# A change to a kernel

A Trainium2 kernel in raw Bass. Each change is traced through the code before it is run; then its result is given, and at the end why.

## The inputs

From the reference program:

~~~python
D_MODEL = 1024
BATCH = 1
SEQ = 256
DEPTH = 1
D_FF = 2816
F_GROUPS = 4
F_GROUP_CH = 128
F_WIDTH = F_GROUPS * F_GROUP_CH
DA_HEADS = 4
DA_HEAD_DIM = 64
DA_V_DIM = 2 * DA_HEAD_DIM
QK_WIDTH = DA_HEADS * 2 * DA_HEAD_DIM
V_WIDTH = DA_HEADS * DA_V_DIM
GATE_WIDTH = 2 * D_MODEL
IN_WIDTH = F_WIDTH + 2 * QK_WIDTH + V_WIDTH + GATE_WIDTH
REL_BUCKETS = 32
REL_MAX_DIST = 128
Q_BLOCK = 128
NORM_EPS = 1e-6
SUBLN_EPS = 1e-5
DEPTH_2 = 2
CHUNK = 64
N_A_LAYERS = DEPTH_2 // 2
N_B_LAYERS = DEPTH_2 - N_A_LAYERS
A_WIDTH = 2 * D_MODEL
A_GROUP_LEN = 128
A_HEAD_CH = 128
A_HEADS = A_WIDTH // A_HEAD_CH
B_HEAD_DIM = 64
B_HEADS = D_MODEL // B_HEAD_DIM
B_WIDTH = B_HEADS * B_HEAD_DIM
B_PREV_CHUNKS = 8
B_BAND = (B_PREV_CHUNKS + 1) * CHUNK
B_LEFT_PAD = B_PREV_CHUNKS * CHUNK
REL_CLIP = 256
N_REL = 2 * REL_CLIP + 1
EPS = 1e-6
NEG_INF = -1e30
_drawn_inputs = setup_inputs
def setup_inputs(seed=0):
    out = dict(first_inputs(seed))
    for name, value in second_inputs(seed + 1).items():
        if name != "x":
            out[name + "_2"] = value
    return out
def setup_inputs(seed=0):
    import zlib
    import numpy as np
    out = dict(_drawn_inputs(seed))
    spreads = {}
    factors = {'ffn1_norm': 4.879,
     'mix_norm': 2.947,
     'lambda_k1': 8.0,
     'lambda_q2': 8.0,
     'subln_g': 7.006,
     'ffn2_norm': 6.946,
     'a_norm_g_2': 3.753,
     'a_ln_g_2': 8.0,
     'a_ln_b_2': 8.0,
     'kv_norm_g_2': 8.0,
     'b_norm_g_2': 8.0,
     'final_norm_g_2': 2.843}
    for name, (base, spread) in spreads.items():
        noise = np.random.default_rng([zlib.crc32(name.encode()), seed]).standard_normal(out[name].shape)
        drawn = base * np.exp(spread * noise) if base else spread * noise
        out[name] = __import__('jax').numpy.asarray(drawn.astype(out[name].dtype))
    for name, factor in factors.items():
        out[name] = (out[name] * factor).astype(out[name].dtype)
    return out
~~~

## The kernel

This version passes the check below. Parts that the changes do not touch are left out, as marked.

~~~python
from contextlib import ExitStack
import numpy as np
import concourse.bass as bass
from concourse import mybir
from concourse.alu_op_type import AluOpType as ALU
P = 128
TOK = 256
NT = TOK // P
D = 1024
KD = D // P
BC = 256
FF = 2816
NF = FF // BC
# ... lines 14 to 43 left out
NTH = {b: n for n, b in enumerate(BLOCKS)}
NB = len(BLOCKS)
NRAW, NHL = 4, 4
# ... lines 47 to 55 left out
RS_COL = {("norm", g, t): (32 + 2 * g + t, 1) for g in (0, 1) for t in range(NT)}
RS_COL |= {("head", 0): (74, 4), ("head", 1): (74, 4)}
RS_COL |= {("norm", 2, t): (36 + t, 1) for t in range(NT)} | {("pair", t): (38 + 2 * t, 2) for t in range(NT)}
RS_COL |= {("ln",): (72, 2)}
RS_COL |= {("norm", g, t): (32 + 2 * g + t, 1) for g in (5, 7) for t in range(NT)}
RS_ORDER = list(RS_COL)
GAINS = ["ffn1_norm", "mix_norm", "ffn2_norm", "final_norm", "a_norm_g_2", "kv_norm_g_2", "b_norm_g_2",
         "final_norm_g_2"]
def rows_done(g, t, half=1):
    return 2 * UNITS.index((g, t)) + half + 1
def squares_done(g, t):
    return 2 * [u for u in UNITS if u[0] != 6].index((g, t)) + 2
SEMS = {
    "hi": "hi parts of weight blocks", "lo": "lo parts of weight blocks", "used": "weight blocks multiplied",
    "x_in0": "x of token tile 0 loaded", "x_in1": "x of token tile 1 loaded",
# ... lines 71 to 77 stand in the diff
    "silu": "first gate (bank G) -> SA", "act_b": "second gate (bank U) -> SB", "h": "h in SBUF",
    "warm": "tables loaded ahead", "hh": "hi part of h", "hl": "lo part of h", "hT": "h of token-major blocks transposed",
    "yab_f": "Fourier half of a yab block multiplied", "gated_f": "Fourier branch gated", "gated_o": "attention branch gated",
    "bias_pos": "positions, bucket table and steps loaded", "bias_rel": "steps of bias_prepare",
    "bias_sign": "ScalarE's signs of key - query - step", "bias_prod": "its products of them with head 3's rises",
    "bias_dve": "VectorE's sums (3 heads a step)", "bias_acc": "GpSimd's additions for head 3",
    "bias_out": "heads 0 and 1 -> SBUF",
    "lam": "VectorE's steps of lambda", "lam_act": "exponentials of lambda",
    "m_q": "Q -> SBUF", "m_k": "K -> SBUF", "m_v": "V -> SBUF", "m_uf": "Fourier input -> SBUF",
    "m_s": "score banks", "m_add": "bias added", "m_max": "row maxima", "m_neg": "negated maxima",
    "m_exp": "exponentials", "m_rcp": "1 / row sums", "m_c2": "lambda / row sum", "m_t2": "second softmax scaled",
    "m_attn": "attention rows", "m_pT_ps": "attention transposed", "m_pT": "and in SBUF", "m_pv": "attention * V",
    "m_on": "o -> SBUF", "m_sq": "o squared", "m_ssq": "sums of o squared", "m_onn": "o normalised (4 a step)",
    "m_oT": "o transposed", "m_oT_hi": "its hi part", "m_oT_lo": "its lo part",
    "m_t1_ps": "channel DFT", "m_t1a": "token tile 0 of it in SBUF", "m_t1b": "token tile 1",
    "m_ft_ps": "token DFT", "m_ft_hi": "its hi part", "m_ft_lo": "its lo part",
    "a_xg": "half rows of X times the final norm's gain", "a_pair": "steps of the two norms' variances",
    "a_v": "v after gelu", "a_bn": "its statistics by 256", "a_mv": "its mean and variance (a token tile each)",
    "a_mu": "its negated mean", "a_zero": "W_s^T masked part",
    "a_par0": "LayerNorm parameters loaded, even blocks", "a_par1": "odd blocks", "a_ws": "W_s loaded", "a_wt_ps": "W_s transposed",
    "a_wt": "and in SBUF (2 parts)", "a_vg": "(v - mean) * gain (2 tiles)", "a_vs": "v after LayerNorm (2 tiles)",
# ... lines 99 to 105 left out
def build(nc, T, out):
# ... lines 107 to 109 left out
    with ctx:
        KB = 1024
        cursor = [-(-nc.sbuf_base // 64) * 64]
        def at(name, cols, dt, offset):
# ... lines 114 to 118 left out
        def sb(name, cols, dt=f32):
            return at(name, cols, dt, region(4 * cols))
        RAW = [sb(f"raw{s}", KD * BC) for s in range(NRAW)]
        HI = [sb(f"hi{s}", KD * BC, f32r) for s in range(NHL)]
        LO = [sb(f"lo{s}", KD * BC, f32r) for s in range(NHL)]
        X = sb("residual", NT * D)
        XN = sb("xn", NT * D)
# ... lines 126 to 128 left out
        GAIN = [sb("gain0", D), sb("gain1", D)]
# ... lines 130 to 132 left out
        IDENT = sb("ident", P)
        ST = sb("stats", 112)
# ... lines 135 to 144 left out
        UF = at("ufT", 512, f32, a0 + 16 * KB)
# ... lines 146 to 159 left out
        WS = at("ws", 2 * P, f32, a0 + 6 * KB)
# ... lines 161 to 165 left out
        PTB = at("probsT", 4 * 3 * P, f32, a0 + 16 * KB)
# ... lines 167 to 170 left out
        G, U, M, R = [ctx.enter_context(nc.psum_tensor(n, [P, 512], f32)) for n in ("pG", "pU", "pM", "pR")]
        ACC = [ctx.enter_context(nc.psum_tensor(f"pAcc{i}", [P, 512], f32)) for i in range(4)]
        XBANK, XBANK_M, XBANK_B = (G, U, M, R), (G, U, R, ACC[0]), (ACC[2], ACC[3], R, ACC[0])
        S = {n: ctx.enter_context(nc.semaphore("s_" + n)) for n in SEMS}
# ... lines 175 to 193 left out
        def load_block(sp, n):
            ph, kind, i = BLOCKS[n]
            s = n % NRAW
            if n >= NRAW:
                sp.wait_ge(S["lo"], n - NRAW + 1)
            if kind == "yab":
                dst = v3(RAW[s][:, :], KD)
                sp.dma_start(dst[:, 0:4, :], cols_of(T["w_fourier_out"][0], i)).then_inc(full[s], 16)
                sp.dma_start(dst[:, 4:8, :], cols_of(T["w_attn_out"][0], i)).then_inc(full[s], 16)
            elif (ph, kind) in ROWS:
                dst = RAW[s][:, :].rearrange("p (r c) -> p r c", r=2)
                sp.dma_start(dst, rows_of(ROWS[ph, kind], i)).then_inc(full[s], 16)
            else:
                w, j = COLS[ph, kind]
                sp.dma_start(v3(RAW[s][:, :], KD), cols_of(w, j + i)).then_inc(full[s], 16)
        def hi(act, n):
            if n < NB:
                act.wait_ge(full[n % NRAW], LANDED[n])
                if n >= NHL:
                    act.wait_ge(S["used"], n - NHL + 1)
                act.activation(HI[n % NHL][:, :], RAW[n % NRAW][:, :], ACT.Copy).then_inc(S["hi"], 1)
# ... lines 215 to 226 left out
        def load_gain(sp, n):
            w = T[GAINS[n]]
            w = w if len(w.shape) == 1 else w[0]
            if n > 1:
                sp.wait_ge(S["xn"], rows_done(n - 2, 1))
            sp.dma_start(GAIN[n % 2][:, :], w.partition_broadcast(P)).then_inc(S[f"gain{n % 2}"], 16)
        def to_features(pe, n, bank, x, k0=0, nk=KD, half_way=0):
            wh, wl = v3(HI[n % NHL][:, :], KD), v3(LO[n % NHL][:, :], KD)
            for f in range(2):
                o = bank[:, f * TOK:(f + 1) * TOK]
                for k in range(nk):
                    if half_way and f == 0 and k == nk // 2:
                        pe.wait_ge(S["xt_lo"], half_way)
                    xh, xl = (v3(x[c][:, :], nk)[:, k, :] for c in range(2))
# ... lines 241 to 243 left out
                    end = pe.matmul(o, wl[:, k0 + k, f * P:(f + 1) * P], xh, start=False, stop=(k == nk - 1))
            return end
        def to_tokens(pe, n, bank, x, tiles=range(NT), half_way=0, ks=range(KD)):
            wh, wl = v3(HI[n % NHL][:, :], KD), v3(LO[n % NHL][:, :], KD)
            for t in tiles:
                o = bank[:, t * BC:(t + 1) * BC]
                for k in ks:
                    if half_way and k == KD // 2:
                        pe.wait_ge(S["xt_lo"], half_way)
                    xh, xl = (v3(x[c][:, :], KD)[:, k, t * P:(t + 1) * P] for c in range(2))
                    pe.matmul(o, xh, wh[:, k, :], start=(k == 0), stop=False)
                    pe.matmul(o, xh, wl[:, k, :], start=False, stop=False)
                    end = pe.matmul(o, xl, wh[:, k, :], start=False, stop=(k == KD - 1))
            return end
        CONTRACT = {"ffn1": "down", "gates": "wout", "ffn2": "down", "gmlp": "aout", "chunk": "bout"}
        COUNT = {"ffn1": NF, "gates": 4, "ffn2": NF, "gmlp": 8, "chunk": 4}
        def h_parts(ph, i):
            if ph == "chunk":
                return HH2[i % 2], HL2[i % 2]
            return (HH_LAST, HL_LAST) if i == COUNT[ph] - 1 else (HH, HL)
        def contract_part(pe, ph, i, t, halves=(0, 1)):
            n = NTH[ph, CONTRACT[ph], i]
            wh, wl = (w[n % NHL][:, :].rearrange("p (r c) -> p r c", r=2) for w in (HI, LO))
            xh, xl = h_parts(ph, i)
            for r in range(2):
                hh, hl = (h[:, r * TOK + t * P:r * TOK + (t + 1) * P] for h in (xh, xl))
                for m, (a, w) in enumerate(((hh, wh), (hh, wl), (hl, wh))):
# ... lines 271 to 276 stand in the diff
            pe.wait_ge(S["hl"], H0[ph] + i + 1)
        def contract(pe, ph, i):
            contract_ready(pe, ph, i)
            contract_part(pe, ph, i, 0)
            contract_part(pe, ph, i, 1).then_inc(S["used"], 1)
        def contract_last(pe, ph, q=None):
            a, b = COUNT[ph] - 2, COUNT[ph] - 1
            contract_ready(pe, ph, a)
            contract_part(pe, ph, a, 0)
            contract_ready(pe, ph, b)
            contract_part(pe, ph, b, 0, (0,)).then_inc(S["acc_end"], 1)
            contract_part(pe, ph, b, 0, (1,)).then_inc(S["acc_end"], 1)
            contract_part(pe, ph, a, 1).then_inc(S["used"], 1)
            contract_part(pe, ph, b, 1, (0,)).then_inc(S["acc_end"], 1)
            if q is not None:
                transposes(pe, q, 0)
            contract_part(pe, ph, b, 1, (1,)).then_inc(S["used"], 1)
        def xt_bank(q, b):
            return (XBANK_B if q == 5 else XBANK_M if q in (1, 4) else XBANK)[b]
        def transposes(pe, q, t):
            g = q if q < 3 else q + 1
            for half in range(2):
                b = 2 * t + half
                pe.wait_ge(S["xn"], rows_done(g, t, half))
                for k in range(4):
                    c = t * D + (4 * half + k) * P
                    end = pe.transpose(xt_bank(q, b)[:, k * P:(k + 1) * P], XN[:, c:c + P], IDENT[:, :])
                end.then_inc(S["xt_ps"], 1)
        def pe_ffn(pe, ph, q, after=None):
            for i in range(NF):
# ... lines 307 to 311 left out
                if i == 0 and ph == "ffn1":
                    pe.wait_ge(S["xt_lo"], 4 * q + 3)
                    to_features(pe, n, G, XT, half_way=4 * q + 4).then_inc(S["used"], 1)
                    pe.wait_ge(S["lo"], n + 2)
                    to_features(pe, n + 1, U, XT).then_inc(S["used"], 1)
                elif i == 0:
                    pe.wait_ge(S["silu"], H0[ph])
                    pe.wait_ge(S["xt_lo"], 4 * q + 1)
# ... lines 320 to 324 left out
                    pe.wait_ge(S["xt_lo"], 4 * q + 3)
                    to_tokens(pe, n, G, XT, (1,), half_way=4 * q + 4).then_inc(S["used"], 1)
                    to_tokens(pe, n + 1, U, XT, (1,)).then_inc(S["used"], 1)
                else:
                    pe.wait_ge(S["silu"], H0[ph] + i)
                    to_features(pe, n, G, XT).then_inc(S["used"], 1)
                    pe.wait_ge(S["lo"], n + 2)
                    pe.wait_ge(S["h"], H0[ph] + i)
                    if i == 1 and ph != "ffn1":
                        for r in range(2):
                            for t in range(NT):
                                end = pe.transpose(M[:, r * TOK + t * P:r * TOK + (t + 1) * P],
                                                   H[:, t * BC + r * P:t * BC + (r + 1) * P], IDENT[:, :])
                        end.then_inc(S["hT"], 1)
                    to_features(pe, n + 1, U, XT).then_inc(S["used"], 1)
# ... lines 340 to 342 left out
        def m_scores(pe, j):
# ... lines 344 to 349 left out
            for h in range(2):
                for s in range(2):
                    r = slice(s * DH, (s + 1) * DH)
                    for qt in range(NT):
                        end = pe.matmul(ACC[2 * h + s][:, qt * TOK:(qt + 1) * TOK],
                                        QT1[r, h * TOK + qt * P:h * TOK + (qt + 1) * P],
                                        KT1[r, h * TOK:(h + 1) * TOK], start=True, stop=True)
                    end.then_inc(S["m_s"], 1)
        def m_dft1(pe, j):
# ... lines 359 to 361 left out
            for t, bank in enumerate((M, R)):
                for g in range(2):
                    end = pe.matmul(bank[:, g * 256:(g + 1) * 256], UF[:, g * TOK + t * P:g * TOK + (t + 1) * P],
                                    CC[:, :], start=True, stop=True)
            end.then_inc(S["m_t1_ps"], 1)
        def m_dft2(pe, j):
            pe.wait_ge(S["m_t1a"], j + 1)
            pe.wait_ge(S["m_t1b"], j + 1)
            for g in range(2):
                for n in range(4):
                    t, c = n // 2, n % 2
                    end = pe.matmul(R[:, g * TOK:(g + 1) * TOK],
                                    (SA, SB)[t][:, g * 256 + c * P:g * 256 + (c + 1) * P],
                                    CS[:, (2 * t + c) * TOK:(2 * t + c + 1) * TOK], start=(n == 0), stop=(n == 3))
            end.then_inc(S["m_ft_ps"], 1)
        def m_pT(pe, j):
            for h in range(2):
                pe.wait_ge(S["m_attn"], 4 * j + 2 * h + 2)
                for qt in range(NT):
                    for kt in range(2):
                        end = pe.transpose(ACC[h][:, kt * TOK + qt * P:kt * TOK + (qt + 1) * P],
                                           XN[:, (2 * h + qt) * 512 + kt * P:(2 * h + qt) * 512 + (kt + 1) * P],
                                           IDENT[:, :])
                end.then_inc(S["m_pT_ps"], 1)
        PVB, OTB = (U, ACC[2]), (ACC[3], ACC[3])
        def m_pv(pe, j):
            pe.wait_ge(S["m_pT"], 2 * j + 2)
            pe.wait_ge(S["m_k"], 2)
            for qt in range(NT):
                for h in range(2):
                    for kt in range(2):
                        end = pe.matmul(PVB[j][:, (2 * qt + h) * P:(2 * qt + h + 1) * P],
# ... lines 394 to 396 left out
        def m_oT(pe, j):
# ... lines 398 to 400 left out
            for qt in range(NT):
                for h in range(2):
                    end = pe.transpose(OTB[j][:, h * TOK + qt * P:h * TOK + (qt + 1) * P],
# ... lines 404 to 482 left out
        def pe_gmlp(pe):
# ... lines 484 to 504 left out
            def w_s_transposed(i):
# ... lines 506 to 508 left out
                for h in range(2):
                    end = pe.transpose(R[:, h * P:(h + 1) * P], WS[:, h * P:(h + 1) * P], IDENT[:, :])
                end.then_inc(S["a_wt_ps"], 1)
            def mix(i):
# ... lines 513 to 516 left out
                for h in range(2):
                    for g in range(NT):
                        end = pe.matmul(M[:, h * TOK + g * P:h * TOK + (g + 1) * P],
# ... lines 520 to 542 left out
        def b_scores(pe, i):
# ... lines 544 to 556 left out
            tile1(G, 1, 2).then_inc(S["b_s"], 1)
# ... lines 558 to 561 left out
            tile1(U, 1, 3).then_inc(S["b_s"], 1)
            tile0(2).then_inc(S["b_s"], 1)
        def b_pT(pe, i):
            pe.wait_ge(S["b_p"], 2 * (i + 1))
            for bank in PT_ORDER[i]:
                if bank is R:
                    for h in range(4):
                        end = pe.transpose(R[:, h * P:(h + 1) * P], XN[:, D + h * P:D + (h + 1) * P], IDENT[:, :])
                else:
# ... lines 571 to 574 left out
                    for c in range(2):
                        h = c + 2 * (bank is U)
                        for kt in range(2):
                            end = pe.transpose(bank[:, (2 * c + kt) * P:(2 * c + kt + 1) * P],
                                               XN[:, h * TOK + kt * P:h * TOK + (kt + 1) * P], IDENT[:, :])
                end.then_inc(S["b_pT_ps"], 1)
        def b_pv(pe, i):
# ... lines 582 to 585 left out
            for h in range(4):
                o = PVB2[i][(h % 2) * DH:(h % 2 + 1) * DH, (h // 2) * TOK:(h // 2 + 1) * TOK]
                pe.matmul(o, v[:, h * DH:(h + 1) * DH], PTB[:, 3 * h * P:(3 * h + 2) * P], start=True, stop=False,
                          skip_group_check=True)
                end = pe.matmul(o[:, P:TOK], v[:, BC + h * DH:BC + (h + 1) * DH], PTB[:, (3 * h + 2) * P:(3 * h + 3) * P],
                                start=False, stop=True, skip_group_check=True)
            end.then_inc(S["b_pv"], 1)
        def pe_chunk(pe):
            def project(kind, i, bank, x):
                n = NTH["chunk", kind, i]
                pe.wait_ge(S["lo"], n + 1)
                (to_tokens if kind == "v" else to_features)(pe, n, bank, x).then_inc(S["used"], 1)
            n = NTH["chunk", "v", 0]
            pe.wait_ge(S["lo"], n + 1)
            pe.wait_ge(S["xt_lo"], 16 + 1)
# ... lines 601 to 605 left out
            pe.wait_ge(S["xt_lo"], 16 + 3)
            to_tokens(pe, n, M, XK, (1,), half_way=16 + 4).then_inc(S["used"], 1)
            to_tokens(pe, n + 1, ACC[1], XK, (1,)).then_inc(S["used"], 1)
# ... lines 609 to 611 left out
            pe.wait_ge(S["xt_lo"], 24)
# ... lines 613 to 640 left out
            project("k", 3, G, XK)
# ... lines 642 to 645 left out
            project("q", 3, U, XT)
# ... lines 647 to 652 left out
            b_pT(pe, 3)
            contract_ready(pe, "chunk", 2)
            contract_part(pe, "chunk", 2, 0)
            pe.wait_ge(S["b_sz"], 4)
            b_pv(pe, 3)
            contract_part(pe, "chunk", 2, 1).then_inc(S["used"], 1)
            contract_ready(pe, "chunk", 3)
# ... lines 660 to 666 stand in the diff
            act.activation(SA[:, :] if (t, c) == (1, 0) else XN[:, half_row(t, c)], X[:, half_row(t, c)], ACT.Square,
                           scale=D ** -0.5,
                           accum_out=ST[:, 4 * g + 2 * t + c:4 * g + 2 * t + c + 1]).then_inc(S["ssq"], 1)
        def variance(dve, g, t):
            dve.wait_ge(S["ssq"], squares_done(g, t))
            c = RS_COL["norm", g, t][0]
            k = 4 * g + 2 * t
            dve.tensor_scalar(ST[:, c:c + 1], ST[:, k:k + 1], ST[:, k + 1:k + 2], 1e-6, ALU.add,
                              ALU.add).then_inc(S["var"], 1)
        def power(pool, what):
            c, w = RS_COL[what]
            pool.wait_ge(S["var"], RS_ORDER.index(what) + 1)
            pool.tensor_tensor(ST[:, c:c + w], ST[:, c:c + w], HALF[:, 0:w], ALU.pow).then_inc(S["rsqrt"], 1)
        def rows(dve, g, t, dst, rstd_of=None):
            what = ("norm", g if rstd_of is None else rstd_of, t)
            c = RS_COL[what][0]
            dve.wait_ge(S["rsqrt"], RS_ORDER.index(what) + 1)
            dve.wait_ge(S[f"gain{g % 2}"], 16 * (g // 2 + 1))
            for n in range(2):
                dve.scalar_tensor_tensor(out=dst[:, half_row(t, n)], in0=X[:, half_row(t, n)], scalar=ST[:, c:c + 1],
                                         in1=GAIN[g % 2][:, n * 512:(n + 1) * 512], op0=ALU.mult,
                                         op1=ALU.mult).then_inc(S["xn"], 1)
        def add_acc(dve, t, c, scale):
            dve.scalar_tensor_tensor(out=X[:, half_row(t, c)], in0=ACC[2 * t + c][:, :], scalar=scale,
                                     in1=X[:, half_row(t, c)], op0=ALU.mult, op1=ALU.add).then_inc(S["res"], 1)
        def xt_dst(x, b):
            t, half = b // 2, b % 2
            return v3(x[:, :], KD)[:, 4 * half:4 * half + 4, t * P:(t + 1) * P]
        def xt_hi(act, q, x, b):
            act.wait_ge(S["xt_ps"], 4 * q + b + 1)
            act.activation(xt_dst(x[0], b), v3(xt_bank(q, b)[:, :], 4), ACT.Copy).then_inc(S["xt_hi"], 1)
        def xt_lo(dve, q, x, b):
            dve.wait_ge(S["xt_hi"], 4 * q + b + 1)
            dve.tensor_tensor(xt_dst(x[1], b), v3(xt_bank(q, b)[:, :], 4), xt_dst(x[0], b).bitcast(f32),
                              ALU.subtract).then_inc(S["xt_lo"], 1)
        def h_hi(act, ph, i):
            if ph == "chunk":
                if i > 1:
                    act.wait_ge(S["used"], NTH[ph, CONTRACT[ph], i - 2] + 1)
            elif 0 < i < COUNT[ph] - 1:
                act.wait_ge(S["used"], NTH[ph, CONTRACT[ph], i - 1] + 1)
            if (ph, i) == ("ffn2", 0):
                act.wait_ge(S["hT"], 1)
                act.activation(HH[:, :], M[:, :], ACT.Copy).then_inc(S["hh"], 1)
# ... lines 711 to 725 stand in the diff
                for c in range(2):
                    act.wait_ge(S["res"], 4 * r + 2 * t + c + 1)
                    square(act, g, t, c)
                hi(act, n + 2 + t)
                xt_hi(act, q, x, 2 * t)
                xt_hi(act, q, x, 2 * t + 1)
        def act_ffn(act, ph):
            for i in range(NF):
# ... lines 734 to 740 left out
                act.activation(SA[:, :], G[:, :], ACT.Silu).then_inc(S["silu"], 1)
# ... lines 742 to 761 left out
        def m_softmax_act(act, j):
            for b in range(4):
                act.wait_ge(S["m_neg"], 2 * j + b // 2 + 1)
                for s in range(2):
                    o = XN[:, b * 512 + s * TOK:b * 512 + (s + 1) * TOK]
                    act.activation(o, o, ACT.Exp, bias=ST[:, 80 + 2 * b + s:81 + 2 * b + s],
                                   accum_out=ST[:, 88 + 2 * b + s:89 + 2 * b + s]).then_inc(S["m_exp"], 1)
        def t1_act(act, n):
            act.wait_ge(S["m_t1_ps"], n)
            act.activation(SA[:, :], M[:, :], ACT.Copy).then_inc(S["m_t1a"], 1)
            act.activation(SB[:, :], R[:, :], ACT.Copy).then_inc(S["m_t1b"], 1)
        def m_pT_act(act, j):
# ... lines 774 to 776 left out
            act.activation(PT1[0][:, :], ACC[0][:, :], ACT.Copy).then_inc(S["m_pT"], 1)
            act.wait_ge(S["m_pT_ps"], 2 * j + 2)
            act.activation(PT1[1][:, :], ACC[1][:, :], ACT.Copy).then_inc(S["m_pT"], 1)
        def ft_act(act, j):
            act.wait_ge(S["m_ft_ps"], j + 1)
            act.activation(FT[0][:, 2 * j * TOK:2 * (j + 1) * TOK], R[:, :], ACT.Copy).then_inc(S["m_ft_hi"], 1)
        def oT_act(act, j):
            act.wait_ge(S["m_oT"], j + 1)
            act.activation(OT[0][:, 2 * j * TOK:2 * (j + 1) * TOK], OTB[j][:, :], ACT.Copy).then_inc(S["m_oT_hi"], 1)
        def m_q_act(act, j):
# ... lines 787 to 789 left out
            act.activation(QT1[:, :], G[:, :], ACT.Copy, scale=DH ** -0.5).then_inc(S["m_q"], 1)
        def m_k_act(act, j):
            act.wait_ge(S["used"], NTH["mixin", "k", j] + 1)
            act.activation(KT1[:, :], U[:, :], ACT.Copy).then_inc(S["m_k"], 1)
        def m_v_act(act, j):
            act.wait_ge(S["used"], NTH["mixin", "v", j] + 1)
            act.activation(V1[j][:, :], (M, ACC[1])[j][:, :], ACT.Copy).then_inc(S["m_v"], 1)
        def m_uf_act(act, j):
# ... lines 798 to 800 left out
            act.activation(UF[:, :], R[:, :], ACT.Copy).then_inc(S["m_uf"], 1)
# ... lines 802 to 827 left out
        def act_gates(act):
            n = NTH["gates", "ga", 0]
            def gate_a(i):
                act.wait_ge(S["used"], NTH["gates", "ga", i] + 1)
                act.wait_ge(S["h"], H0["gates"] + i)
                act.activation(SA[:, :], G[:, :], ACT.Sigmoid).then_inc(S["silu"], 1)
            def gate_b(i):
                act.wait_ge(S["used"], NTH["gates", "gb", i] + 1)
                act.wait_ge(S["h"], H0["gates"] + i)
                act.activation(SB[:, :], U[:, :], ACT.Sigmoid).then_inc(S["act_b"], 1)
# ... lines 838 to 871 left out
        def act_pair(act, n):
            hi(act, n + 1)
            def square_to(m, src, k):
                if m > 1:
                    act.wait_ge(S["ssq"], 12 + m - 1)
                act.activation((SA, SB)[m % 2][:, :], src, ACT.Square, scale=D ** -0.5,
                               accum_out=ST[:, k:k + 1]).then_inc(S["ssq"], 1)
# ... lines 879 to 923 left out
        def act_chunk(act):
            n = NTH["chunk", "v", 0]
            def v(i):
# ... lines 927 to 929 left out
                act.activation(V2[i % 3][:, :], (M, ACC[1], M, M)[i][:, :], ACT.Copy).then_inc(S["b_v"], 1)
            def k(i):
# ... lines 932 to 936 left out
                act.activation(KT2[:, :], G[:, :], ACT.Copy).then_inc(S["b_k"], 1)
            def q(i):
# ... lines 939 to 941 left out
                act.activation(QT2, U[:, :], ACT.Copy, scale=DH ** -0.5).then_inc(S["b_q"], 1)
# ... lines 943 to 947 left out
            def exps(i):
                for c in range(8):
# ... lines 950 to 953 left out
                    act.activation(o, o, ACT.Exp, bias=ST[:, 80 + c:81 + c],
                                   accum_out=ST[:, 88 + c:89 + c]).then_inc(S["b_exp"], 1)
            def p_t(i):
                if i:
                    act.wait_ge(S["b_pv"], i)
                for bank in PT_ORDER[i]:
                    if bank is not R:
                        two = slice(2, 4) if bank is U else slice(0, 2)
                        act.wait_ge(S["b_pT_ps"], pt_count(i, bank))
                        act.activation(v3(PTB[:, :], 4)[:, two, P:3 * P], v3(bank[:, :], 2),
                                       ACT.Copy).then_inc(S["b_pTa"], 1)
# ... lines 965 to 1017 left out
        def h_lo(dve, ph, i):
            dve.wait_ge(S["hh"], H0[ph] + i + 1)
            a, b = h_parts(ph, i)
            src = M if (ph, i) == ("ffn2", 0) else H
            dve.tensor_tensor(b[:, :], src[:, :], a[:, :].bitcast(f32), ALU.subtract).then_inc(S["hl"], 1)
        def dve_turn(dve, r, g, q, ph, scale, x, n):
            lo_half(dve, n + 1, 0)
            for c in range(2):
                dve.wait_ge(S["acc_end"], 3 * r + c + 1)
                add_acc(dve, 0, c, scale)
            lo_half(dve, n + 1, 1)
            variance(dve, g, 0)
            rows(dve, g, 0, XN)
            dve.wait_ge(S["acc_end"], 3 * r + 3)
            add_acc(dve, 1, 0, scale)
            xt_lo(dve, q, x, 0)
            xt_lo(dve, q, x, 1)
            dve.wait_ge(S["used"], NTH[ph, CONTRACT[ph], COUNT[ph] - 1] + 1)
            add_acc(dve, 1, 1, scale)
            variance(dve, g, 1)
            rows(dve, g, 1, XN)
            lo_half(dve, n + 2, 0)
            xt_lo(dve, q, x, 2)
            xt_lo(dve, q, x, 3)
# ... lines 1042 to 1066 stand in the diff
            q0 = 3 * TOK
            dve.tensor_scalar(kh, POS[:, 0:TOK], 12, None, ALU.arith_shift_right).then_inc(S["bias_rel"], 1)
            dve.tensor_scalar(kl, POS[:, 0:TOK], 4095, None, ALU.bitwise_and).then_inc(S["bias_rel"], 1)
            dve.tensor_scalar(POS[:, q0 + 2:q0 + 4], POS[:, q0:q0 + 2], 12, None,
                              ALU.arith_shift_right).then_inc(S["bias_rel"], 1)
            dve.tensor_scalar(POS[:, q0 + 4:q0 + 6], POS[:, q0:q0 + 2], 4095, None,
                              ALU.bitwise_and).then_inc(S["bias_rel"], 1)
            dve.wait_ge(S["bias_rel"], 4)
            dve.tensor_copy(ST[:, 96:100], POS[:, q0 + 2:q0 + 6]).then_inc(S["bias_rel"], 1)
            dve.wait_ge(S["bias_rel"], 5)
            for t in range(NT):
                dve.tensor_scalar(BTMP[:, t * TOK:(t + 1) * TOK], kh, ST[:, 96 + t:97 + t], 4096.0, ALU.subtract,
                                  ALU.mult).then_inc(S["bias_rel"], 1)
            dve.wait_ge(S["bias_rel"], 7)
            for t in range(NT):
                dve.scalar_tensor_tensor(out=REL[:, t * TOK:(t + 1) * TOK], in0=kl, scalar=ST[:, 98 + t:99 + t],
                                         in1=BTMP[:, t * TOK:(t + 1) * TOK], op0=ALU.subtract,
                                         op1=ALU.add).then_inc(S["bias_rel"], 1)
# ... lines 1085 to 1095 left out
            dve.tensor_tensor(BASE[:, :], RBI[:, first:first + h4], RBI[:, final:final + h4],
                              ALU.add).then_inc(S["bias_rel"], 1)
            dve.wait_ge(S["bias_rel"], 13)
            dve.tensor_scalar(rises, rises, 0.5, None, ALU.mult).then_inc(S["bias_rel"], 1)
            dve.tensor_scalar(BASE[:, :], BASE[:, :], 0.5, None, ALU.mult).then_inc(S["bias_rel"], 1)
# ... lines 1101 to 1109 left out
        def bias_sign(act, s):
# ... lines 1111 to 1119 left out
            if s == 0:
                act.activation(B1_OF[:, :, 3, :], v3(SGN[0][:, :], NT), ACT.Identity, bias=BASE[:, 3:4],
                               scale=rise).then_inc(S["bias_prod"], 1)
            else:
                if s > 2:
                    act.wait_ge(S["bias_acc"], s - 2)
                act.activation(PROD[s % 2], SGN[s % 4][:, :], ACT.Copy, scale=rise).then_inc(S["bias_prod"], 1)
        def bias_out(act):
            act.wait_ge(S["bias_dve"], 3 * NSTEP)
            for h, bank in enumerate((M, R)):
                act.activation(B1_OF[:, :, h, :], v3(bank[:, :], NT), ACT.Copy).then_inc(S["bias_out"], 1)
        def bias_sum(dve, s):
# ... lines 1132 to 1136 left out
            for h in range(3):
                rise = STAB[:, 4 * s + h:4 * s + h + 1]
                total = (v3(M[:, :], NT), v3(R[:, :], NT), B1_OF[:, :, 2, :])[h]
                if s == 0:
                    dve.tensor_scalar(total, v3(SGN[0][:, :], NT), rise, BASE[:, h:h + 1], ALU.mult,
                                      ALU.add).then_inc(S["bias_dve"], 1)
                else:
                    dve.scalar_tensor_tensor(out=total, in0=v3(SGN[s % 4][:, :], NT), scalar=rise, in1=total,
                                             op0=ALU.mult, op1=ALU.add).then_inc(S["bias_dve"], 1)
        LAM = 64
        def lambda_dve(dve):
            dve.wait_ge(S["const_in"], 16 * 7)
            for n in range(2):
                a = LQ[:, 2 * n * DH:(2 * n + 1) * DH]
                dve.tensor_tensor(a, a, LQ[:, (2 * n + 1) * DH:(2 * n + 2) * DH], ALU.mult).then_inc(S["lam"], 1)
            dve.wait_ge(S["lam"], 2)
            for n in range(2):
                dve.tensor_reduce(ST[:, LAM + n:LAM + n + 1], LQ[:, 2 * n * DH:(2 * n + 1) * DH], AX.X,
                                  ALU.add).then_inc(S["lam"], 1)
# ... lines 1156 to 1159 left out
            dve.tensor_scalar(ST[:, LAM + 5:LAM + 6], ST[:, LAM + 4:LAM + 5], -LAMBDA_INIT, None,
                              ALU.add).then_inc(S["lam"], 1)
            dve.tensor_scalar(SUBG[:, :], SUBG[:, :], 1.0 - LAMBDA_INIT, None, ALU.mult).then_inc(S["lam"], 1)
# ... lines 1163 to 1242 left out
            dve.tensor_scalar(r, r, 1.0 / VDIM1, 1e-5, ALU.mult, ALU.add).then_inc(S["var"], 1)
# ... lines 1244 to 1322 left out
                dve.tensor_scalar(v2, v2, g1, None, ALU.add).then_inc(S["var"], 1)
# ... lines 1324 to 1412 left out
            dve.tensor_scalar(ST[:, 72:74], mv[:, :, 1], 1e-6, None, ALU.add).then_inc(S["var"], 1)
# ... lines 1414 to 1439 left out
        def b_softmax(dve, i):
# ... lines 1441 to 1443 left out
            for n, bank in enumerate((G, U)):
                dve.wait_ge(S["b_s"], 4 * i + 2 * n + 1)
                dve.tensor_tensor(v3(XN[:, 0:D], 4)[:, n::2, ::-1], v3(bank[:, :], 2)[:, :, ::-1], hb[:, n::2, :],
                                  ALU.add).then_inc(S["b_add"], 1)
            dve.wait_ge(S["b_add"], 3 * i + 2)
            dve.tensor_reduce(ST[:, 80:84], v3(XN[:, 0:D], 4), AX.X, ALU.max).then_inc(S["b_max"], 1)
            dve.wait_ge(S["b_max"], 2 * i + 1)
            dve.tensor_scalar(ST[:, 80:84], ST[:, 80:84], -1.0, None, ALU.mult).then_inc(S["b_neg"], 1)
            dve.wait_ge(S["b_s"], 4 * i + 4)
            dve.tensor_tensor(v3(XN[:, D:1536], 4)[:, :, ::-1], v3(R[:, :], 4)[:, :, ::-1], hb[:, :, 0:P],
                              ALU.add).then_inc(S["b_add"], 1)
            dve.wait_ge(S["b_add"], 3 * i + 3)
            dve.tensor_reduce(ST[:, 84:88], v3(XN[:, D:1536], 4), AX.X, ALU.max).then_inc(S["b_max"], 1)
            dve.wait_ge(S["b_max"], 2 * i + 2)
            dve.tensor_scalar(ST[:, 84:88], ST[:, 84:88], -1.0, None, ALU.mult).then_inc(S["b_neg"], 1)
        def b_probs(dve, i):
# ... lines 1460 to 1462 left out
            for o, c, w in ((XN[:, 0:D], 88, TOK), (XN[:, D:1536], 92, P)):
                dve.tensor_tensor(v3(o, 4), v3(o, 4), fbc(ST[:, c:c + 4], w), ALU.mult).then_inc(S["b_p"], 1)
        def b_pT_dve(dve, i):
            if i:
                dve.wait_ge(S["b_pv"], i)
            dve.wait_ge(S["b_pT_ps"], pt_count(i, R))
            dve.tensor_copy(v3(PTB[:, :], 4)[:, :, 0:P], v3(R[:, :], 4)).then_inc(S["b_pTb"], 1)
        def b_h(dve, i):
            dve.wait_ge(S["b_pv"], i + 1)
            dve.wait_ge(S["b_sz"], i + 1)
            dve.wait_ge(S["hl"], H0["chunk"] + i)
            dve.tensor_tensor(H[:, :], PVB2[i][:, :], SA[:, :], ALU.mult).then_inc(S["h"], 1)
# ... lines 1475 to 1521 left out
        def pool_bias(pool):
            for s in range(1, NSTEP):
                pool.wait_ge(S["bias_prod"], s + 1)
                pool.wait_ge(S["lo"], AFTER_LO[s])
                if s > 1:
                    pool.wait_ge(S["bias_acc"], s - 1)
                pool.tensor_tensor(B1_OF[:, :, 3, :], B1_OF[:, :, 3, :], v3(PROD[s % 2], NT), ALU.add).then_inc(S["bias_acc"], 1)
        def load_ln_params(pool, i):
            pool.dma_start(APAR[i % 2][:, :], T["a_par"][i, :].partition_broadcast(P)).then_inc(S[f"a_par{i % 2}"], 16)
# ... lines 1531 to 1536 stand in the diff
            for t in range(NT):
                sp.dma_start(X[:, t * D:(t + 1) * D], T["x"][0, t * P:(t + 1) * P, :]).then_inc(S[f"x_in{t}"], 16)
            load_gain(sp, 0)
            for n in range(LEAD):
                load_block(sp, n)
            load_gain(sp, 1)
            for m, name in enumerate(("lambda_q1", "lambda_k1", "lambda_q2", "lambda_k2")):
                sp.dma_start(LQ[:, m * DH:(m + 1) * DH], T[name][0].partition_broadcast(P)).then_inc(S["const_in"], 16)
            sp.dma_start(SUBG[:, :], T["subln_g"][0].partition_broadcast(P)).then_inc(S["const_in"], 16)
            sp.dma_start(CC[:, :], T["dft_ch"]).then_inc(S["const_in"], 16)
            sp.dma_start(CS[:, :].rearrange("p (t c k) -> p t c k", t=NT, c=2), T["dft_tok"]).then_inc(S["const_in"], 16)
            for n in range(LEAD, NB):
                b = BLOCKS[n - LEAD]
                if b == ("gates", "ga", 0):
                    load_gain(sp, 2)
                elif b == ("ffn2", "gate", 0):
                    load_gain(sp, 3)
                elif b == ("ffn2", "gate", 1):
                    load_gain(sp, 4)
                elif b == ("gmlp", "z", 0):
                    load_gain(sp, 5)
# ... lines 1558 to 1568 stand in the diff
            pool.memset(IDENT[:, :], 0.0).then_inc(S["ident"], 1)
            pool.memset(HALF[:, :], -0.5).then_inc(S["half"], 1)
            pool.wait_ge(S["ident"], 1)
            pool.affine_select(out=IDENT[:, :], in_=IDENT[:, :], compare_op=ALU.not_equal, fill=1.0, base=0,
                               pattern=[[-1, P]], channel_multiplier=1).then_inc(S["ident"], 1)
            pool.wait_ge(S["half"], 1)
            power(pool, ("norm", 0, 0))
            power(pool, ("norm", 0, 1))
            pool_bias(pool)
            for what in RS_ORDER[2:RS_ORDER.index(("pair", 1)) + 1]:
                power(pool, what)
            pool.wait_ge(S["res"], 12)
# ... lines 1581 to 1583 left out
            power(pool, ("ln",))
            for i in range(7):
                pool.wait_ge(S["a_wt_ps"], i + 1)
                load_w_s(pool, i + 1)
                if i < 6:
                    pool.wait_ge(S["a_zu"], i + 1)
                    load_ln_params(pool, i + 2)
            power(pool, ("norm", 5, 0))
            power(pool, ("norm", 5, 1))
            pool.wait_ge(S["res"], 16)
# ... lines 1594 to 1599 stand in the diff
            act.dma_start(POS[:, 0:TOK], T["positions"][0].partition_broadcast(P),
                          allow_slow_non_contiguous=True).then_inc(S["bias_pos"], 16)
            act.dma_start(POS[:, 3 * TOK:3 * TOK + NT], T["positions"][0].rearrange("(t p) -> p t", p=P),
                          allow_slow_non_contiguous=True).then_inc(S["bias_pos"], 16)
            act.dma_start(RBI[:, :], T["rel_bias"].rearrange("b h -> (b h)").partition_broadcast(P),
                          allow_slow_non_contiguous=True).then_inc(S["bias_pos"], 16)
            act.dma_start(STAB[:, 4 * NSTEP:5 * NSTEP], T["steps"].partition_broadcast(P),
                          allow_slow_non_contiguous=True).then_inc(S["bias_pos"], 16)
            for t in range(NT):
                act.wait_ge(S[f"x_in{t}"], 16)
                square(act, 0, t, 0)
                square(act, 0, t, 1)
            xt_hi(act, 0, XT, 0)
            xt_hi(act, 0, XT, 1)
            hi(act, 0)
            xt_hi(act, 0, XT, 2)
            xt_hi(act, 0, XT, 3)
            hi(act, 1)
            hi(act, 2)
            act_ffn(act, "ffn1")
            act_turn(act, 0, 1, 1, XT, NTH["mixin", "v", 0])
            act_mixin(act)
            act_gates(act)
            act_turn(act, 1, 2, 2, XT, NTH["ffn2", "gate", 0])
            act_ffn(act, "ffn2")
            act_pair(act, NTH["vgate", "v", 0])
# ... lines 1626 to 1632 stand in the diff
            rows(dve, 0, 0, XN)
            variance(dve, 0, 1)
            rows(dve, 0, 1, XN)
            xt_lo(dve, 0, XT, 0)
            xt_lo(dve, 0, XT, 1)
            lo(dve, 0)
            xt_lo(dve, 0, XT, 2)
            xt_lo(dve, 0, XT, 3)
            lo(dve, 1)
            lo(dve, 2)
            dve_ffn(dve, "ffn1")
            dve_mixin(dve)
            dve_gates(dve)
            dve_ffn(dve, "ffn2")
# ... lines 1647 to 1655 stand in the diff
            pe_ffn(pe, "ffn1", 0, 1)
            pe_mixin(pe)
            pe_gates(pe)
            pe_ffn(pe, "ffn2", 2, 3)
            pe_gmlp(pe)
            pe_chunk(pe)
def kernel(**inputs):
# ... lines 1663 to 1672 left out
    parts = [arrays.pop(name).reshape(AW // BC, BC) for name in ("a_ln_g_2", "a_ln_b_2", "a_b_s_2")]
# ... lines 1674 to 1681 left out
~~~

## The check

Each version is built for the chip and then run in the instruction-level simulator with its race detector on. The run must end, and the outputs must be finite and agree with the reference within bounds. A version can fail by a data race, a semaphore race, a deadlock, NaN or inf, wrong values, a read of memory that it has not written, or a refusal by the build. The simulator fills memory that was never written with NaN and refuses most reads of bytes that still belong to an earlier tile.

## Change 1, to the kernel above

~~~diff
--- before.py
+++ after.py
@@ -71,7 +71,9 @@
     "const_in": "lambda vectors, subln gain and DFT matrices loaded",
     "gain0": "norm gains loaded into GAIN[0]", "gain1": "norm gains loaded into GAIN[1]",
     "ident": "identity (2 steps)", "half": "the exponent -1/2",
-    "acc_end": "banks of ACC that TensorE has ended (3 a phase; the last one counts in used)",
+    "acc_end": "banks of ACC that TensorE has ended (3 a phase; the last one, at the end its last half, counts in used)",
+    "end_gain": "halves of the last gain in banks", "end_xg": "last norm: a half row of X times the gain",
+    "end_row": "and times the power", "end_var": "all but the last quarter row in its variance",
     "res": "half rows of X that took ACC", "ssq": "half rows squared", "var": "variances for GpSimd",
     "rsqrt": "powers by GpSimd", "xn": "half rows normalised", "xt_ps": "banks of transposed rows",
     "xt_hi": "their hi parts", "xt_lo": "their lo parts", "out_done": "output stored",
@@ -271,6 +273,16 @@
                     for c in halves:
                         end = pe.matmul(ACC[2 * t + c][:, :], a, w[:, r, c * 512:(c + 1) * 512],
                                         start=(i == 0 and r == 0 and m == 0), stop=False, skip_group_check=True)
+            return end
+        def contract_end(pe, half):
+            n = NTH["chunk", "bout", 3]
+            wh, wl = (w[n % NHL][:, :].rearrange("p (r c) -> p r c", r=2) for w in (HI, LO))
+            xh, xl = h_parts("chunk", 3)
+            for r in range(2):
+                hh, hl = (h[:, r * TOK + P:(r + 1) * TOK] for h in (xh, xl))
+                for m, (a, w) in enumerate(((hh, wh), (hh, wl), (hl, wh))):
+                    end = pe.matmul((R if half else ACC[3])[:, 0:BC], a, w[:, r, 512 + half * BC:512 + (half + 1) * BC],
+                                    start=(half == 1 and r == 0 and m == 0), stop=False, skip_group_check=True)
             return end
         def contract_ready(pe, ph, i):
             pe.wait_ge(S["lo"], NTH[ph, CONTRACT[ph], i] + 1)
@@ -660,7 +672,8 @@
             contract_part(pe, "chunk", 3, 0, (0,)).then_inc(S["acc_end"], 1)
             contract_part(pe, "chunk", 3, 0, (1,)).then_inc(S["acc_end"], 1)
             contract_part(pe, "chunk", 3, 1, (0,)).then_inc(S["acc_end"], 1)
-            contract_part(pe, "chunk", 3, 1, (1,)).then_inc(S["used"], 1)
+            contract_end(pe, 0).then_inc(S["acc_end"], 1)
+            contract_end(pe, 1).then_inc(S["used"], 1)
         def half_row(t, c):
             return slice(t * D + c * 512, t * D + (c + 1) * 512)
         def square(act, g, t, c):
@@ -711,15 +724,26 @@
                 return
             act.wait_ge(S["h"], H0[ph] + i + 1)
             act.activation(h_parts(ph, i)[0][:, :], H[:, :], ACT.Copy).then_inc(S["hh"], 1)
-        def act_norm(act, r, g, q=None, x=None):
-            for t, c in ((0, 0), (0, 1), (1, 0), (1, 1)):
-                if q is not None and (t, c) == (1, 0):
-                    xt_hi(act, q, x, 0)
-                act.wait_ge(S["res"], 4 * r + 2 * t + c + 1)
-                square(act, g, t, c)
-            if q is not None:
-                for b in range(1, 4):
-                    xt_hi(act, q, x, b)
+        LAST = D + 512
+        def act_end(act):
+            act.wait_ge(S["gain1"], 16 * 4)
+            for c, bank in enumerate((G, U)):
+                act.activation(bank[:, :], GAIN[1][:, c * 512:(c + 1) * 512], ACT.Copy).then_inc(S["end_gain"], 1)
+            for t, c in ((0, 0), (0, 1), (1, 0)):
+                act.wait_ge(S["res"], 16 + 2 * t + c + 1)
+                square(act, 7, t, c)
+            for n, k in enumerate((31, 108)):
+                act.wait_ge(S["res"], 19 + n + 1)
+                cols = slice(LAST + n * BC, LAST + (n + 1) * BC)
+                act.activation(XN[:, cols], X[:, cols], ACT.Square, scale=D ** -0.5,
+                               accum_out=ST[:, k:k + 1]).then_inc(S["ssq"], 1)
+            k = RS_COL["norm", 7, 1][0]
+            act.wait_ge(S["rsqrt"], RS_ORDER.index(("norm", 7, 1)) + 1)
+            act.wait_ge(S["end_xg"], 1)
+            o = XN[:, half_row(1, 0)]
+            act.activation(o, o, ACT.Copy, scale=ST[:, k:k + 1]).then_inc(S["end_row"], 1)
+            act.wait_ge(S["end_row"], 1)
+            store(act, 1, 0)
         def act_turn(act, r, g, q, x, n):
             hi(act, n + 1)
             for t in range(NT):
@@ -1042,25 +1066,33 @@
             lo_half(dve, n + 2, 1)
             if r < 3:
                 lo(dve, n + 3)
-        def dve_residual(dve, r, g, ph, scale, dst):
+        def dve_end(dve):
+            def row(t, c):
+                k = RS_COL["norm", 7, t][0]
+                dve.wait_ge(S["rsqrt"], RS_ORDER.index(("norm", 7, t)) + 1)
+                dve.wait_ge(S["end_gain"], c + 1)
+                dve.scalar_tensor_tensor(out=XN[:, half_row(t, c)], in0=(G, U)[c][:, :], scalar=ST[:, k:k + 1],
+                                         in1=X[:, half_row(t, c)], op0=ALU.mult, op1=ALU.mult).then_inc(S["xn"], 1)
             for b in range(3):
-                dve.wait_ge(S["acc_end"], 3 * r + b + 1)
-                add_acc(dve, b // 2, b % 2, scale)
+                dve.wait_ge(S["acc_end"], 12 + b + 1)
+                add_acc(dve, b // 2, b % 2, 1.0)
                 if b == 1:
-                    variance(dve, g, 0)
-                    rows(dve, g, 0, dst)
-                    if g == 3:
-                        variance(dve, 4, 0)
-                        rows(dve, 4, 0, XN)
-            dve.wait_ge(S["used"], NTH[ph, CONTRACT[ph], COUNT[ph] - 1] + 1)
-            add_acc(dve, 1, 1, scale)
-        def dve_norm1(dve, q, g, x):
-            xt_lo(dve, q, x, 0)
-            variance(dve, g, 1)
-            xt_lo(dve, q, x, 1)
-            rows(dve, g, 1, XN)
-            xt_lo(dve, q, x, 2)
-            xt_lo(dve, q, x, 3)
+                    variance(dve, 7, 0)
+            dve.wait_ge(S["acc_end"], 12 + 4)
+            add_acc(dve, 1, 1, 1.0)
+            dve.wait_ge(S["used"], NTH["chunk", "bout", 3] + 1)
+            dve.wait_ge(S["res"], 16 + 4)
+            o = X[:, LAST + BC:LAST + 2 * BC]
+            dve.scalar_tensor_tensor(out=o, in0=R[:, 0:BC], scalar=1.0, in1=o, op0=ALU.mult, op1=ALU.add).then_inc(S["res"], 1)
+            row(0, 0)
+            dve.wait_ge(S["ssq"], squares_done(7, 1))
+            dve.tensor_scalar(ST[:, 109:110], ST[:, 30:31], ST[:, 31:32], 1e-6, ALU.add, ALU.add).then_inc(S["end_var"], 1)
+            dve.wait_ge(S["end_var"], 1)
+            dve.wait_ge(S["ssq"], squares_done(7, 1) + 1)
+            k = RS_COL["norm", 7, 1][0]
+            dve.tensor_scalar(ST[:, k:k + 1], ST[:, 109:110], ST[:, 108:109], None, ALU.add).then_inc(S["var"], 1)
+            row(0, 1)
+            row(1, 1)
         def bias_prepare(dve):
             dve.wait_ge(S["bias_pos"], 64)
             kh, kl = POS[:, TOK:2 * TOK], POS[:, 2 * TOK:3 * TOK]
@@ -1531,6 +1563,9 @@
         def load_w_s(pool, i):
             ws = T["a_w_s_2"][0].rearrange("(n h) t s -> t n h s", h=2)
             pool.dma_start(v3(WS[:, :], 2), ws[:, i, :, :]).then_inc(S["a_ws"], 16)
+        def store(engine, t, c):
+            rows_out = out[0].rearrange("(t p) (n c) -> t n p c", p=P, n=2)
+            engine.dma_start(rows_out[t, c], XN[:, half_row(t, c)]).then_inc(S["out_done"], 16)
         block = ctx.enter_context(nc.Block())
         @block.sync
         def _(sp):
@@ -1558,11 +1593,12 @@
                     load_gain(sp, 6)
                 load_block(sp, n)
             load_gain(sp, 7)
-            rows_out = out[0].rearrange("(t p) (n c) -> t n p c", p=P, n=2)
-            for t in range(NT):
-                for n in range(2):
-                    sp.wait_ge(S["xn"], rows_done(7, t, n))
-                    sp.dma_start(rows_out[t, n], XN[:, half_row(t, n)]).then_inc(S["out_done"], 16)
+            sp.wait_ge(S["xn"], rows_done(7, 0, 0))
+            store(sp, 0, 0)
+            sp.wait_ge(S["xn"], rows_done(7, 0, 1))
+            store(sp, 0, 1)
+            sp.wait_ge(S["xn"], rows_done(7, 0, 1) + 1)
+            store(sp, 1, 1)
             sp.wait_ge(S["out_done"], 4 * 16)
         @block.gpsimd
         def _(pool):
@@ -1594,6 +1630,9 @@
             src = bass.AP(T["b_rel_bias_2"].tensor, P + 1, [[1, P], [NREL2, HEADS2], [1, TOK]])
             pool.dma_start(v3(HB[:, :], HEADS2), src).then_inc(S["b_hb"], 16)
             power(pool, ("norm", 7, 0))
+            pool.wait_ge(S["res"], 16 + 3)
+            pool.wait_ge(S["gain1"], 16 * 4)
+            pool.tensor_tensor(XN[:, half_row(1, 0)], X[:, half_row(1, 0)], GAIN[1][:, 0:512], ALU.mult).then_inc(S["end_xg"], 1)
             power(pool, ("norm", 7, 1))
         @block.scalar
         def _(act):
@@ -1626,7 +1665,7 @@
             act_gmlp(act)
             act_turn(act, 3, 5, 4, XK, NTH["chunk", "v", 0])
             act_chunk(act)
-            act_norm(act, 4, 7)
+            act_end(act)
         @block.vector
         def _(dve):
             variance(dve, 0, 0)
@@ -1647,9 +1686,7 @@
             dve_pair(dve, NTH["vgate", "v", 0])
             dve_gmlp(dve)
             dve_chunk(dve)
-            dve_residual(dve, 4, 7, "chunk", 1.0, XN)
-            variance(dve, 7, 1)
-            rows(dve, 7, 1, XN)
+            dve_end(dve)
         @block.tensor
         def _(pe):
             pe.wait_ge(S["ident"], 2)
~~~

### Trace

1. The hunks in order.
 - SEMS gains `end_gain`, `end_xg`, `end_row` and `end_var`.
 - `contract_end` splits the last matmuls for ACC[3]: half 0 goes to ACC[3][:, 0:256], half 1 to R[:, 0:256]. `acc_end` gets a fourth increment in the chunk phase.
 - `act_end` replaces `act_norm`: G and U take the gain, three half-row and two quarter-row squares follow, then a scaled copy and a store.
 - `dve_end` replaces `dve_residual` and `dve_norm1`, with ST columns 108 and 109 in use.
 - `store` is added. SP issues three stores and ScalarE one.
 - GpSimd multiplies X(1,0) by GAIN[1] into XN(1,0).
 - The calls at the ends of the queues change.

2. Arithmetic of the split. Before, block 3 added 6 matmuls of 512 columns to ACC[3]. Now half 0 reads `w[:, r, 512:768]` and half 1 `w[:, r, 768:1024]`, each for r = 0, 1 and three hi/lo products. The stationary slice `r * TOK + P:(r + 1) * TOK` is token tile 1. Half 0 has `start` false everywhere and adds to blocks 0 to 2. Half 1 starts afresh in R at r = 0, m = 0, so R holds only block 3's part. `add_acc(dve, 1, 1, 1.0)` takes all 512 columns of ACC[3], with blocks 0 to 2 in its upper 256, and then R is added to X[1792:2048]. Every product counts once.

3. Does starting in R clear a live group or meet a reader? The PSUM page says that the first matmul clears has_written bits over the whole 2 KiB bank on the quadrants written. R and ACC[3] are separate tensors of 2 KiB per partition, so ACC[3] is untouched. R was last used by attention transposes, copied in `b_pT_dve(3)`, or as a projection bank. `contract_ready(pe, "chunk", 3)` waits on `hl` for i = 3, which VectorE raises after `b_h(3)` and so after its R reads. Any ScalarE read of R for the gate would be covered by `b_sz` >= 4. The old contents are finished with.

4. Bank conflicts during the tail. TensorE raises `acc_end` to 13, 14, 15, then 16 after ACC[3]. VectorE reads ACC[0], ACC[1], ACC[2] at 13 to 15 and ACC[3] at 16. TensorE is then in R, and VectorE reads R only after `used` reaches NTH+1. No same-bank pair remains. The earlier phases raise 3 each, 12 in all, which matches `12 + b + 1`.

5. G and U as gain stores: can TensorE or VectorE still use them? ScalarE comes here after `act_chunk`. Its last lines are left out, but `h_hi` for i = 3 must be issued there, because `hl` needs `hh`, and it waits for `h` = H0+4. That follows VectorE's `b_h(3)`, its wait on `b_pv` = 4, and TensorE's earlier G/U writes. After `b_pv(3)` TensorE uses only ACC and R. VectorE `row` reads G at `end_gain` 1 and U at 2, so the U write never meets its read. The writes are fp32, legal for ScalarE, and each VectorE instruction has one PSUM tensor.

6. Gain load. GAIN[1] takes n = 1, 3, 5, 7, so 64 means that all landed. `load_gain(7)` waits for `rows_done(5, 1)`, hence the old gain is read before it is overwritten. ScalarE and GpSimd both wait for 64. SP reaches this load after its weight blocks and needs nothing from the tail, so no cycle arises.

7. `res` counts. The base is 16. VectorE raises 17, 18, 19, 20, then 21 for the R quarter. ScalarE waits 17, 18, 19 for the half rows, 20 for X[1536:1792] and 21 for X[1792:2048]. The first quarter's square may overlap VectorE's R addition, but that writes X[1792:2048] only. VectorE waits for `res` >= 20 before it reads and writes the columns just produced, which closes the same-engine hazard.

8. `ssq` counts. With base s, the values are s+1 (ST 28), s+2 (29), s+3 (30), s+4 (31) and s+5 (108). `squares_done(7, 0)` is s+2 and `squares_done(7, 1)` is s+4. VectorE first forms ST109 = ST30 + ST31 + 1e-6, waits for `end_var` 1 and s+5, then writes ST109 + ST108 to ST47. RS_COL gives 32 + 14 + 1 = 47. Columns 108 and 109 lie inside 112, and any earlier use precedes the tail. The variance is complete and every source is written.

9. XN, region by region. (0,0) and (0,1): ScalarE's square scratch is finished at s+2, which VectorE waits for in `variance` before `row`. (1,1): scratch is finished at s+5, before `row(1, 1)`. (1,0): `square` with t = 1, c = 0 writes SA, not XN. Is SA still read? Its reader `b_h(3)` precedes `res` 19. GpSimd therefore owns XN[1024:1536], at `res` >= 19. TensorE's transposes of those columns came before `b_pv(3)`, and VectorE's additions are later still, so nothing overlaps.

10. Same-engine reads of X by `row`. The Trainium skill's VectorE page warns that program order alone does not make a read after write safe. X(0,0) and X(0,1) are covered by the `ssq` s+2 wait, behind which ScalarE had waited for `res` 17 and 18. X(1,1) is covered by s+5, behind `res` 21. `row` multiplies gain by power by X, the same product as before.

11. GpSimd order: power (7,0), `end_xg`, power (7,1). The first needs VectorE's variance of tile 0, issued before its `acc_end` 15 wait. `end_xg` needs `res` 19. The last needs `var`, which VectorE raises after `row(0, 0)`; that row needs only power (7,0) and `end_gain`. ScalarE waits on `rsqrt` only after all squares are issued. No cycle is found. `var` stays in RS_ORDER order. GpSimd touches only SBUF.

12. The ScalarE scaled copy. It waits for `rsqrt` of (7,1) and `end_xg` 1, reads XN(1,0) and ST47, writes in place, and waits for `end_row` 1 before its store. A [P,1] scale operand is legal by the ScalarE page, and the queue may issue DMAs.

13. Stores. `xn` rises in the order (0,0), (0,1), (1,1), to base+1, +2, +3. SP waits for exactly these and stores the same half rows. `out_done` has four increments of 16 from two queues, and the only wait is for the total of 64, so partial counts cannot satisfy it. The four DRAM destinations are disjoint. `store` is defined before the blocks run.

14. Removed helpers. The printed calls of `act_norm` and `dve_residual` are both replaced, and none of `dve_norm1` is printed. Calls in omitted lines cannot be judged, but the ffn2 end has its own `act_pair` and `dve_pair`.

15. Forecast: no fault was found. The riskiest new access is the overwrite of G and U with the gain, closed by the wait on `h` for i = 3 in `h_hi`. Next is the restart of R, closed by `contract_ready` for block 3. Small doubt remains over the omitted end of `act_chunk`. The version should pass.

Verdict before the run: it passes the check (chance of passing: 91 in 100).

### Result

The version passed the check. It also gave the right result on a Trainium2 chip.

## Why change 1 passed

A near version failed with a data race:

~~~text
PsumBankConflict: PSUM bank conflict (core 0): DVE READ(pAcc3) and the earlier PE WRITE(pAcc3) both use PSUM bank 7, partitions 0-31, and nothing orders them: the earlier instruction is PE instruction #6250 and engine DVE is only synchronized with PE instructions through #6244.
Prior Instruction I-9813 :  PE Matmult out=[dt.float32@pAcc3_set+256:[[512, 128], [1, 256]]] in=[dt.float32r@hi1_54_set+1792:[[2048, 128], [1, 256]], dt.float32r@h_lo_c1_123_set+384:[[512, 128], [1, 128]]] start_tensor_calc=False stop_tensor_calc=False tile_size=(128, 128) tile_position=(0, 0)  update:S[s_used]++1
[cut]
~~~

From that version to this one:

~~~diff
--- before.py
+++ after.py
@@ -281,7 +281,7 @@
             for r in range(2):
                 hh, hl = (h[:, r * TOK + P:(r + 1) * TOK] for h in (xh, xl))
-                for a, w in ((hh, wh), (hh, wl), (hl, wh)):
-                    end = pe.matmul(ACC[3][:, half * BC:(half + 1) * BC], a, w[:, r, 512 + half * BC:512 + (half + 1) * BC],
-                                    start=False, stop=False, skip_group_check=True)
+                for m, (a, w) in enumerate(((hh, wh), (hh, wl), (hl, wh))):
+                    end = pe.matmul((R if half else ACC[3])[:, 0:BC], a, w[:, r, 512 + half * BC:512 + (half + 1) * BC],
+                                    start=(half == 1 and r == 0 and m == 0), stop=False, skip_group_check=True)
             return end
         def contract_ready(pe, ph, i):
@@ -1079,12 +1079,10 @@
                 if b == 1:
                     variance(dve, 7, 0)
-            for n in range(2):
-                if n == 0:
-                    dve.wait_ge(S["acc_end"], 12 + 4)
-                else:
-                    dve.wait_ge(S["used"], NTH["chunk", "bout", 3] + 1)
-                cols = slice(LAST + n * BC, LAST + (n + 1) * BC)
-                dve.scalar_tensor_tensor(out=X[:, cols], in0=ACC[3][:, n * BC:(n + 1) * BC], scalar=1.0, in1=X[:, cols],
-                                         op0=ALU.mult, op1=ALU.add).then_inc(S["res"], 1)
+            dve.wait_ge(S["acc_end"], 12 + 4)
+            add_acc(dve, 1, 1, 1.0)
+            dve.wait_ge(S["used"], NTH["chunk", "bout", 3] + 1)
+            dve.wait_ge(S["res"], 16 + 4)
+            o = X[:, LAST + BC:LAST + 2 * BC]
+            dve.scalar_tensor_tensor(out=o, in0=R[:, 0:BC], scalar=1.0, in1=o, op0=ALU.mult, op1=ALU.add).then_inc(S["res"], 1)
             row(0, 0)
             dve.wait_ge(S["ssq"], squares_done(7, 1))
~~~

The split lets VectorE start on the last half row while TensorE still multiplies the final 256 columns. That is safe only if the two engines are in different banks. The line that decides it is `pe.matmul((R if half else ACC[3])[:, 0:BC], ...)`: half 1 goes to R, so after `acc_end` reaches 16 nothing writes ACC[3]. `add_acc(dve, 1, 1, 1.0)` may then read all 512 columns of it, and R is read only after `used`.

In the near version, half 1 wrote `ACC[3][:, half * BC:(half + 1) * BC]`, while VectorE read columns 0 to 255 after `acc_end` 16. The message names that pair: matmul #6250, writing `pAcc3_set+256` and updating `s_used`, against a DVE read of pAcc3 synchronised only through #6244. The six matmuls of half 1 lie between. The columns are disjoint, but the bank is the same. The message and the Trainium skill's PSUM page both count conflicts per bank and quadrant, not per address.

R must restart, which `start=(half == 1 and r == 0 and m == 0)` does. Its sum then joins X behind `dve.wait_ge(S["res"], 16 + 4)`, which orders it after the previous VectorE write of the same columns.

The trace in hindsight. The forecast was right. Step 4 decided it: TensorE is in R when VectorE reads ACC[3], and R waits for `used`. Steps 2 and 3 close the restart and the clearing of bits, and step 7 closes the X update. The closing step ranked the overwrite of G and U as riskiest; the near run shows that the ACC[3] bank was the place that broke. Recounted: six matmuls a half, `acc_end` 16, `res` 21, `ssq` s+5 and column 47 all stand. Step 3's possible gate read of R, step 5's end of `act_chunk`, step 8's earlier use of columns 108 and 109 and step 14's unseen calls rested on left-out lines; the pass settles them for the simulator, and the chip run gave the right result.

To carry over. When a PSUM accumulation is split so that another engine can read the first half early, check that the remaining matmuls write a different bank or quadrant, since disjoint columns of one bank and quadrant still conflict. Then check that the new bank's first matmul restarts it and that its sum is added after a wait.
